# A change to a kernel

A Trainium2 kernel in Tile for eight cores. Each change is traced through the code before it is run; then its result is given, and at the end why.

## The inputs

From the reference program:

~~~python
D_MODEL = 1024
BATCH = 1
SEQ = 256
DEPTH = 2
CHUNK = 64
HEAD_DIM = 64
A_HEADS = 8
A_WIDTH = A_HEADS * HEAD_DIM
A_LEFT_CHUNKS = 8
A_BAND = (A_LEFT_CHUNKS + 1) * CHUNK
REL_CLIP = 256
POOL_WINDOWS = (2, 4, 8, 16)
POOL_GROUPS = 4
POOL_GROUP_DIM = 128
B_WIDTH = POOL_GROUPS * POOL_GROUP_DIM
C_HEADS = 4
C_QK_WIDTH = C_HEADS * 2 * HEAD_DIM
C_V_DIM = 2 * HEAD_DIM
C_WIDTH = C_HEADS * C_V_DIM
Q_BLOCK = 128
ROPE_THETA = 500000.0
ROPE_DIM = HEAD_DIM // 4
N_BRANCH = 3
IN_SIZES = [A_WIDTH] * 3 + [B_WIDTH] + [C_QK_WIDTH] * 2 + [C_WIDTH] + [D_MODEL] * N_BRANCH
D_IN = sum(IN_SIZES)
N_EXPERTS = 64
TOP_K = 8
N_GROUPS = 8
TOPK_GROUPS = 4
EXPERT_DIM = 256
ROUTED_SCALE = 2.5
DISPATCH_BLOCK = 128
DN_ALPHA = (2 * DEPTH) ** 0.25
DN_BETA = (8 * DEPTH) ** -0.25
LN_EPS = 1e-5
RMS_EPS = 1e-5
kernel_name = "hybrid_chunk_causal_moe_trunk"
_drawn_inputs = setup_float32
def setup_float32(seed: int = 0) -> dict:
    key = jax.random.key(0)
    ks = jax.random.split(key, 24)
    L, D, E, F = DEPTH, D_MODEL, N_EXPERTS, EXPERT_DIM
    def nrm(k, shape, scale):
        return jax.random.normal(k, shape, jnp.float32) * scale
    return {
        "x": nrm(ks[0], (BATCH, SEQ, D), 1.0),
        "w_in": nrm(ks[1], (L, D, D_IN), D ** -0.5),
        "rel_bias": nrm(ks[2], (L, A_HEADS, 2 * REL_CLIP + 1), 0.2),
        "pool_w": nrm(ks[3], (L, POOL_GROUPS, POOL_GROUP_DIM, POOL_GROUP_DIM), POOL_GROUP_DIM ** -0.5),
        "pool_scale": 1.0 + nrm(ks[4], (L, B_WIDTH), 0.05),
        "lambda_q1": nrm(ks[5], (L, HEAD_DIM), 0.1),
        "lambda_k1": nrm(ks[6], (L, HEAD_DIM), 0.1),
        "lambda_q2": nrm(ks[7], (L, HEAD_DIM), 0.1),
        "lambda_k2": nrm(ks[8], (L, HEAD_DIM), 0.1),
        "subln_g": 1.0 + nrm(ks[9], (L, C_V_DIM), 0.05),
        "w_branch_a": nrm(ks[10], (L, A_WIDTH, D), A_WIDTH ** -0.5),
        "w_branch_b": nrm(ks[11], (L, B_WIDTH, D), B_WIDTH ** -0.5),
        "w_branch_c": nrm(ks[12], (L, C_WIDTH, D), C_WIDTH ** -0.5),
        "w_out": nrm(ks[13], (L, D, D), D ** -0.5 * DN_BETA),
        "ln1_g": 1.0 + nrm(ks[14], (L, D), 0.05),
        "ln1_b": nrm(ks[15], (L, D), 0.02),
        "router_w": nrm(ks[16], (L, D, E), D ** -0.5),
        "router_bias": nrm(ks[17], (L, E), 0.01),
        "expert_w_gate_up": nrm(ks[18], (L, E, D, 2 * F), D ** -0.5),
        "expert_w_down": nrm(ks[19], (L, E, F, D), F ** -0.5 * DN_BETA),
        "shared_w_gate_up": nrm(ks[20], (L, D, 2 * F), D ** -0.5),
        "shared_w_down": nrm(ks[21], (L, F, D), F ** -0.5 * DN_BETA),
        "ln2_g": 1.0 + nrm(ks[22], (L, D), 0.05),
        "ln2_b": nrm(ks[23], (L, D), 0.02),
    }
def setup_float32(seed=0):
    import zlib
    import numpy as np
    out = dict(_drawn_inputs(seed))
    spreads = {}
    factors = {}
    for name, (base, spread) in spreads.items():
        noise = np.random.default_rng([zlib.crc32(name.encode()), seed]).standard_normal(out[name].shape)
        drawn = base * np.exp(spread * noise) if base else spread * noise
        out[name] = __import__('jax').numpy.asarray(drawn.astype(out[name].dtype))
    for name, factor in factors.items():
        out[name] = (out[name] * factor).astype(out[name].dtype)
    return out
def setup_inputs():
    return {k: jnp.asarray(v).astype(jnp.bfloat16) for k, v in setup_float32(0).items()}
~~~

## The kernel

This version passes the check below. Parts that the changes do not touch are left out, as marked.

~~~python
import numpy as np
import concourse.bass as bass
from concourse import mybir
BF = mybir.dt.bfloat16
F16 = mybir.dt.float16
F32 = mybir.dt.float32
ALU = mybir.AluOpType
ACT = mybir.ActivationFunctionType
AX = mybir.AxisListType
ALL = ("core_a", "core_b", "hbm")
GROUPS = [list(range(8))]
CAP = 4.9
ALPHA = 4 ** 0.25
NEG = -60000.0
def input_shard_spec():
    return {
        "rel_bias": (None, ALL, None),
        "pool_w": (None, ("core_a", "core_b"), None, "hbm"),
        "pool_scale": (None, ALL),
        "w_branch_a": (None, None, ALL),
        "w_branch_b": (None, None, ALL),
        "w_branch_c": (None, None, ALL),
        "expert_w_gate_up": (None, ALL, None, None),
        "expert_w_down": (None, ALL, None, None),
        "shared_w_down": (None, ALL, None),
    }
def _tables():
    p = np.arange(128)
    ident = np.eye(128)
    perm = np.zeros((128, 128))
    cos = np.ones((128, 256))
    sin = np.zeros((128, 256))
    inv = 500000.0 ** (-np.arange(0, 16, 2) / 16.0)
    ang = np.arange(256)[None, :] * inv[:, None]
    for c in (0, 64):
        for d in range(8):
            perm[c + d + 8, c + d] = -1.0
            perm[c + d, c + d + 8] = 1.0
            cos[c + d] = cos[c + d + 8] = np.cos(ang[d])
            sin[c + d] = sin[c + d + 8] = np.sin(ang[d])
# ... lines 41 to 53 left out
    iota = np.ones((128, 1)) * (np.arange(64) + 1)[None, :]
    common = np.concatenate([ident, perm, cos, sin, mrow, q2, blk, sel4, tri, np.ones((128, 128)), iota], 1)
    t = np.arange(256)
    per = []
# ... lines 58 to 68 left out
def kernel(tc, ins, outs):
    import contextlib
    with contextlib.ExitStack() as st:
        st.enter_context(tc.manual_schedule())
        _Kernel(tc, ins, outs, st).run()
class _Kernel:
    def __init__(self, tc, ins, outs, st):
        self.tc, self.ins, self.outs, self.nc = tc, ins, outs, tc.nc
        self.pool = st.enter_context(tc.sbuf_pool(name="sb", bufs=1))
        self.wp = st.enter_context(tc.sbuf_pool(name="wp", bufs=1))
        self.ep = st.enter_context(tc.sbuf_pool(name="ep", bufs=8))
        self.wk = st.enter_context(tc.sbuf_pool(name="wk", bufs=1))
        self.psum = st.enter_context(tc.psum_pool(name="ps", bufs=8))
        self.hist = []
        self.gate = None
        self.turn = 0
    def bank(self, name, dt=F32):
        return self.psum.tile([128, 512 if dt == F32 else 1024], dt, tag="b", name=name)
    def after(self, inst, prev, why):
        self.tc.add_manual_dep(inst, prev.name, mybir.DependencyInfo(mybir.DependencyClass.Sync, mybir.DependencyReason.DATA), reason=why)
    def load(self, out, in_, cap=CAP):
        d = self.nc.sync.dma_start(out=out, in_=in_).ins
        if self.gate is not None:
            self.after(d, self.gate, "exchange first")
            self.gate = None
        rows = 1
        for n in out.shape[:-1]:
# ... lines 96 to 105 left out
    def load_wz(self, l, depth, between=None):
        wz = self.wp.tile([128, 8, 1088], BF, name="wz", tag="wz")
        src = self.ins["w_in"][l].rearrange("(k p) c -> p k c", p=128)
        pid, hd = self.pid, self.hd
        def part(cols):
            for base, mul, w, o in cols:
                self.load(wz[:, :, o:o + w], src[:, :, bass.ds(mul + base, w)], depth)
        part(((2560, hd * 128, 128, 256), (2048, hd * 128, 128, 128),
              (0, pid * 64, 64, 0), (512, pid * 64, 64, 64)))
        if between is not None:
            between()
        part(((3072, hd * 128, 128, 448), (1024, pid * 64, 64, 384), (1536, hd * 128, 128, 576)))
        return wz, lambda a=0, b=3: part(((3584, pid * 128, 128, 704), (4608, pid * 128, 128, 832), (5632, pid * 128, 128, 960))[a:b])
    def load_bias(self, l, G, depth):
        rb = self.ins["rel_bias"][l, 0]
        for i in range(2):
            self.load(G[:, i, :], bass.AP(tensor=rb.tensor, offset=rb.offset + 1 + 128 * i, ap=[[1, 128], [1, 256]]), depth)
    def load_mixer_a(self, l, depth, G=None):
        wp, ins, load = self.wp, self.ins, self.load
        d = {}
        if G is None:
            G = wp.tile([128, 2, 256], BF, name="G", tag="G")
            self.load_bias(l, G, depth)
        d["G"] = G
        pw = d["pw"] = wp.tile([128, 64], BF, name="pw", tag="pw")
        load(pw[:], ins["pool_w"][l, 0], depth)
        psc = d["psc"] = wp.tile([128, 1], BF, name="psc", tag="psc")
        load(psc[64:128, :], ins["pool_scale"][l].rearrange("(d o) -> d o", o=1), depth)
        sg = d["sg"] = wp.tile([128, 1], BF, name="sg", tag="sg")
        load(sg[:], ins["subln_g"][l].rearrange("(d o) -> d o", o=1), depth)
        return d
    def load_mixer_b(self, l, d, depth):
        wp, ins, load = self.wp, self.ins, self.load
        wab = d["wab"] = wp.tile([128, 8, 128], BF, name="wab", tag="wab")
        wc = d["wc"] = wp.tile([128, 4, 128], BF, name="wc", tag="wc")
        load(wab[0:64], ins["w_branch_a"][l].rearrange("(r p) c -> p r c", p=64), depth)
        load(wab[64:128], ins["w_branch_b"][l].rearrange("(r p) c -> p r c", p=64), depth)
        def rest():
            load(wc[:], ins["w_branch_c"][l].rearrange("(r p) c -> p r c", p=128), depth)
# ... lines 145 to 147 left out
        if l == 0:
            wo = d["wo"] = self.wk.tile([128, 1024], BF, name="wo0", tag="fd")
            load(wo[:], ins["w_out"][l, bass.ds(self.pid * 128, 128), :], depth)
    def load_wo(self, l, d, depth):
        wo = d["wo"] = self.wp.tile([128, 8, 1024], BF, name="wo", tag="wo")
        s = self.ins["w_out"][l].rearrange("(r p) c -> p r c", p=128)
        for r in range(0, 8, 2):
            self.load(wo[:, r:r + 2, :], s[:, r:r + 2, :], depth)
    def load_router(self, l, d, depth):
        wp, ins, load = self.wp, self.ins, self.load
        rw = d["rw"] = wp.tile([128, 8, 64], BF, name="rw", tag="rw")
        load(rw[:], ins["router_w"][l].rearrange("(k p) c -> p k c", p=128), depth)
        rbb = d["rbb"] = wp.tile([32, 64], BF, name="rbb", tag="rbb")
        load(rbb[:], ins["router_bias"][l].partition_broadcast(32), depth)
    def load_shared(self, l, d, depth):
        wp, ins, load = self.wp, self.ins, self.load
        wsg = d["wsg"] = wp.tile([128, 8, 64], BF, name="wsg", tag="wsg")
        ssrc = ins["shared_w_gate_up"][l].rearrange("(k p) c -> p k c", p=128)
        for u in range(2):
            load(wsg[:, :, 32 * u:32 * u + 32], ssrc[:, :, bass.ds(self.pid * 32 + 256 * u, 32)], depth)
        wsd = d["wsd"] = wp.tile([32, 1024], BF, name="wsd", tag="wsd")
        load(wsd[:], ins["shared_w_down"][l], depth)
    def expert_parts(self, l, experts):
        def parts():
            for p in range(4):
                for e in (2 * p, 2 * p + 1):
                    s = self.ins["expert_w_gate_up"][l, e].rearrange("(k p) c -> p k c", p=128)
                    gu = experts[e][0] = self.ep.tile([128, 8, 512], BF, name="gu", tag="gu")
                    for h in range(2):
                        self.load(gu[:, 4 * h:4 * h + 4, :], s[:, 4 * h:4 * h + 4, :])
                        yield
                for e in (2 * p, 2 * p + 1):
                    experts[e][1] = self.ep.tile([128, 2, 1024], BF, name="dn", tag="dn")
                    self.load(experts[e][1][:], self.ins["expert_w_down"][l, e].rearrange("(k p) c -> p k c", p=128))
                    yield
        it, done = parts(), [0]
        def upto(n):
            while done[0] < min(n, 24):
                next(it)
                done[0] += 1
        return upto
    def layer_norm(self, t32, l, which, outs):
        nc, wk, V, mm = self.nc, self.wk, self.nc.vector, self.nc.tensor.matmul
        mv = self.mv
        jk = wk.tile([128, 256], F16, name="jk2", tag="at")
        nc.scalar.activation(jk[:], t32[:], ACT.Square, accum_out=mv[:, 1:2])
        pm = self.bank("pm")
        V.tensor_scalar_mul(mv[:, 2:3], mv[:, 0:1], -1.0)
        mm(pm[:, 0:3], lhsT=self.blk32[:], rhs=self.epsv[:], start=True, stop=False)
        self.warm(2)
        mm(pm[:, 0:3], lhsT=self.blk32[:], rhs=mv[:], start=False, stop=True)
        self.warm(3)
        var = wk.tile([128, 1], F32, name="var", tag="var")
        V.tensor_scalar(out=var[:], in0=pm[:, 0:1], scalar1=pm[:, 2:3], scalar2=pm[:, 1:2], op0=ALU.mult, op1=ALU.add)
        rstd = wk.tile([128, 1], F32, name="rstd", tag="rstd")
        nc.gpsimd.tensor_tensor(out=rstd[:], in0=var[:], in1=self.mhalf[:], op=ALU.pow)
        u = wk.tile([128, 256], F32, name="u", tag="u")
        V.scalar_tensor_tensor(out=u[:], in0=t32[:], scalar=pm[:, 0:1], in1=self.lnb[:, l, 2 * which, :], op0=ALU.subtract, op1=ALU.mult)
        for o in outs:
            V.scalar_tensor_tensor(out=o[:], in0=u[:], scalar=rstd[:], in1=self.lnb[:, l, 2 * which + 1, :], op0=ALU.mult, op1=ALU.add)
    def warm(self, n):
        b = self.bank("warm")
        for _ in range(n):
            g = self.nc.tensor.matmul(b[:], lhsT=self.zero[:, 0:128], rhs=self.zero[:], start=True, stop=True)
        return g.ins
    def collective(self, outs, sems=1):
        self.turn = 1 - self.turn
        return self.tc.collective(replica_groups=GROUPS, shared_outs=outs, sems=sems, stream=self.turn)
    def run(self):
        nc, tc, ins, pool, wk, bank = self.nc, self.tc, self.ins, self.pool, self.wk, self.bank
        V, S, mm = nc.vector, nc.scalar, nc.tensor.matmul
# ... lines 219 to 227 left out
        self.zero = pool.tile([128, 512], F16, name="zero")
        V.memset(self.zero[:], 0.0)
        self.warm(6)
        xf = ins["x"][0]
        xin = [wk.tile([128, 1024], BF, name=f"xin{i}", tag="ysl", bufs=2) for i in range(2)]
        identb = pool.tile([128, 128], BF, name="identb")
        tab = pool.tile([128, common.shape[1]], F16, name="tab")
        ptab = pool.tile([128, per.shape[2]], F16, name="ptab")
        xres0 = pool.tile([128, 256], BF, name="xres0")
        lamin = pool.tile([128, 4, 2, 64], BF, name="lamin")
        lnp = wk.tile([4, 2, 4, 256], BF, name="lnp", tag="ysb")
        S.dma_start(out=identb[:], in_=identb_d[:, :])
        nc.sync.dma_start(out=xin[0][:], in_=xf[0:128, :])
        S.dma_start(out=xin[1][:], in_=xf[128:256, :])
        S.dma_start(out=tab[:, 0:n1], in_=common_d[:, 0:n1])
        S.dma_start(out=ptab[:], in_=per_d[bass.ds(pid, 1)].rearrange("o p c -> (o p) c"))
        G0 = self.wp.tile([128, 2, 256], BF, name="G", tag="G")
# ... lines 245 to 256 left out
        experts = [[None, None] for _ in range(8)]
        more_experts = self.expert_parts(0, experts)
        o = 0
        cut = {}
        for nm, w in (("ident", 128), ("perm", 128), ("cos", 256), ("sin", 256), ("mrow", 192), ("q2", 128), ("blk", 128), ("sel4", 128), ("tri", 128), ("ones", 128), ("iota", 64)):
            cut[nm] = tab[:, o:o + w]
            o += w
        ident = cut["ident"]
        cosq, sinq, maskc, mg = ptab[:, 0:128], ptab[:, 128:256], ptab[:, 256:512], ptab[:, 512:1024]
        mv = self.mv = pool.tile([128, 3], F32, name="mv")
        mhalf = self.mhalf = pool.tile([128, 1], F32, name="mhalf")
        V.memset(mhalf[:], -0.5)
        epsv = self.epsv = pool.tile([128, 3], F32, name="epsv")
        V.memset(epsv[:], 0.0)
        V.memset(epsv[:, 1:2], 256e-5)
        xTc = wk.tile([128, 8, 256], BF, name="xT0", tag="xc")
        for i in range(2):
# ... lines 274 to 276 left out
            for a in range(2):
                (V.tensor_copy if a else S.copy)(
                    xTc[:, 4 * a:4 * a + 4, 128 * i:128 * i + 128],
                    pt[:, 512 * a:512 * a + 512].rearrange("p (c t) -> p c t", c=4))
            self.warm(2)
        lnb = self.lnb = pool.tile([128, 2, 4, 256], BF, name="lnb")
        lamv = pool.tile([128, 2], F32, name="lamv")
        blk32 = self.blk32 = pool.tile([128, 128], F32, name="blk32")
        sel4b = pool.tile([4, 128], BF, name="sel4b")
        LAM0 = [0.8 - 0.6 * float(np.exp(-0.3 * l)) for l in range(2)]
        def setup_lambda():
            lp = wk.tile([128, 2, 2, 64], F32, name="lp", tag="th", bufs=2)
            V.tensor_mul(lp[:], lamin[:, 0:4:2], lamin[:, 1:4:2])
            ls = pool.tile([128, 2, 2], F32, name="ls")
            V.tensor_reduce(out=ls[:], in_=lp[:], axis=AX.X, op=ALU.add)
            le = pool.tile([128, 2, 2], F32, name="le")
            S.activation(le[:], ls[:], ACT.Exp)
            V.tensor_sub(lamv[:], le[:, 0, :], le[:, 1, :])
            for l in range(2):
                V.tensor_scalar_add(lamv[:, l:l + 1], lamv[:, l:l + 1], LAM0[l])
        def setup_params():
            V.tensor_copy(blk32[:], cut["blk"])
            V.tensor_copy(sel4b[:], cut["sel4"][0:4, :])
            for l in range(2):
                for a in range(2):
                    pb = bank("pb")
                    mm(pb[:], lhsT=sel4b[:], rhs=lnp[:, l, 2 * a:2 * a + 2, :], start=True, stop=True)
                    S.copy(lnb[:, l, 2 * a:2 * a + 2, :].rearrange("p a f -> p (a f)"), pb[:])
        slot_q = lambda c: (c % 2) * 4 + c // 2
        xres = xres0
        xT = None
        for l in range(2):
            if l == 0:
                moving = lambda c: xTc[:, c, :]
                mine_q = lambda c: xTc[:, c, bass.ds(half * 128, 128)]
                r3 = lambda ap: ap
            else:
# ... lines 314 to 316 left out
                xTc = wk.tile([128, 8, 256], F16, name="xTc", tag="xc")
                for a in range(2):
                    (V.tensor_copy if a else nc.gpsimd.tensor_copy)(xTc[:].rearrange("p (j a) (r t) -> p a r j t", a=2, r=8)[:, a], xT[:, :, 4 * a:4 * a + 4, :])
            Y = wk.tile([128, 8, 384], F16, name="Y", tag="rx", bufs=2)
            with self.collective([Y[:]]) as cc:
                mt = wk.tile([128, 4096], F16, name="mt", tag="mt")
# ... lines 323 to 326 left out
                msg = wk.tile([128, 384], F16, name="msg", tag="msg")
                bkc, bq, bqk = bank("bkc"), bank("bq"), bank("bqk")
                for k in range(8):
                    g = mm(r3(bkc[:, 0:256]), lhsT=wz[:, k, 256:384], rhs=moving(k), start=k == 0, stop=k == 7)
                if l:
                    more_experts(3)
                for k in range(8):
                    mm(r3(bq[:, 0:128]), lhsT=wz[:, k, 128:256], rhs=mine_q(k), start=k == 0, stop=k == 7)
                kc = wk.tile([128, 256], F16, name="kc", tag="kc")
                S.copy(kc[:], bkc[:, 0:256])
                qc = wk.tile([128, 128], F16, name="qc", tag="qc")
                S.mul(qc[:], bq[:, 0:128], 0.125)
                if not l:
                    self.warm(4)
                for k in range(8):
                    mm(r3(bqk[:, 0:256]), lhsT=wz[:, k, 0:128], rhs=moving(k), start=k == 0, stop=k == 7)
                mm(bkc[:, 256:512], lhsT=cut["perm"], rhs=kc[:], start=True, stop=True)
                mm(bq[:, 128:256], lhsT=cut["perm"], rhs=qc[:], start=True, stop=True)
                kr = wk.tile([128, 256], F16, name="kr", tag="kr")
                k1 = wk.tile([128, 256], F16, name="k1", tag="k1")
                qr = wk.tile([128, 128], F16, name="qr", tag="qr")
                q1 = wk.tile([128, 128], F16, name="q1", tag="q1")
                V.tensor_mul(kr[:], kc[:], cut["cos"])
                V.tensor_mul(qr[:], qc[:], cosq)
                qa = wk.tile([64, 256], F16, name="qa", tag="qa")
                S.mul(qa[:], bqk[0:64, 0:256], 0.125)
                ka = wk.tile([64, 256], F16, name="ka", tag="ka")
                S.copy(ka[:], bqk[64:128, 0:256])
                V.tensor_mul(k1[:], bkc[:, 256:512], cut["sin"])
                V.tensor_add(kr[:], kr[:], k1[:])
                V.tensor_mul(q1[:], bq[:, 128:256], sinq)
                V.tensor_add(qr[:], qr[:], q1[:])
                def project_values():
                    for i in range(2):
                        bv = bank("bv")
                        for k in range(8):
                            mm(bv[:, 0:320], lhsT=xTc[:, k, 128 * i:128 * i + 128], rhs=wz[:, k, 384:704], start=k == 0, stop=k == 7)
                        S.copy(vt[:, i, :], bv[:, 0:320])
                def score():
                    G = mix["G"]
                    sC = [bank(f"sC{c}") for c in range(2)]
                    for c in range(2):
                        dst = sC[c][:, 0:256]
                        mm(dst, lhsT=qr[64 * c:64 * c + 64, :], rhs=kr[64 * c:64 * c + 64, :], start=True, stop=False)
                        mm(dst, lhsT=ident, rhs=maskc, start=False, stop=True)
                    sA = bank("sA")
                    for i in range(2):
                        n = 128 * (i + 1)
                        dst = sA[:, 256 * i:256 * i + n]
                        mm(dst, lhsT=qa[:, 128 * i:128 * i + 128], rhs=ka[:, 0:n], start=True, stop=False)
                        lo = 256 - n
                        mm(dst, lhsT=ident, rhs=G[:, i, lo:256][:, ::-1], start=False, stop=False)
                        mm(sA[:, 256 * i + n - 64:256 * i + n], lhsT=cut["mrow"][0:1, 0:128], rhs=cut["mrow"][0:1, 128:192], start=False, stop=True)
                    return sA, sC
                nmx = wk.tile([128, 4], F32, name="nmx", tag="nmx")
                sm = wk.tile([128, 4], F32, name="sm", tag="sm")
                rs = wk.tile([128, 4], F32, name="rs", tag="rs")
                def softmax(sA, sC):
                    for c in range(2):
                        V.tensor_reduce(out=nmx[:, 2 + c:3 + c], in_=sC[c][:, 0:256], axis=AX.X, op=ALU.max, negate=True)
                        S.activation(pC[:, c, :], sC[c][:, 0:256], ACT.Exp, bias=nmx[:, 2 + c:3 + c], accum_out=sm[:, 2 + c:3 + c])
                    for i in range(2):
                        n = 128 * (i + 1)
                        V.tensor_reduce(out=nmx[:, i:i + 1], in_=sA[:, 256 * i:256 * i + n], axis=AX.X, op=ALU.max, negate=True)
                        S.activation(pA[:, 128 * i:128 * i + n], sA[:, 256 * i:256 * i + n], ACT.Exp, bias=nmx[:, i:i + 1], accum_out=sm[:, i:i + 1])
                if l:
                    project_values()
                    sA, sC = score()
                    pmx = bank("pmx")
                    for i in range(2):
                        mm(pmx[:, 0:256], lhsT=vt[:, i, 192:320], rhs=mg[:, 256 * i:256 * i + 256], start=i == 0, stop=i == 1)
                    softmax(sA, sC)
                else:
                    self.warm(4)
                    sA, sC = score()
                    self.warm(3)
                    softmax(sA, sC)
                    setup_lambda()
                    project_values()
                    pmx = bank("pmx")
                    for i in range(2):
# ... lines 408 to 410 left out
                at = wk.tile([128, 256], F16, name="at", tag="at")
                V.scalar_tensor_tensor(out=at[:], in0=pC[:, 0, :], scalar=rs[:, 2:3], in1=pC[:, 1, :], op0=ALU.mult, op1=ALU.subtract)
                V.reciprocal(rs[:, 0:2], sm[:, 0:2])
                for i in range(2):
                    V.tensor_scalar_mul(pAn[:, 128 * i:128 * i + 128 * (i + 1)], pA[:, 128 * i:128 * i + 128 * (i + 1)], rs[:, i:i + 1])
                mx = wk.tile([128, 256], F16, name="mx", tag="mx")
                S.copy(mx[:], pmx[:, 0:256])
                last_gate = [None]
                def gates(b):
                    bg = bank("bg")
                    for k in range(8):
                        last_gate[0] = mm(r3(bg[:, 0:256]), lhsT=wz[:, k, 704 + 128 * b:832 + 128 * b], rhs=moving(k), start=k == 0, stop=k == 7)
                    return lambda: S.activation(gt[:, b, :], bg[:, 0:256], ACT.Tanh, scale=0.5)
                late = [gates(b) for b in range(2)] if l else []
                ptC = bank("ptC", F16)
                for n, blkin in enumerate((at[:, 0:128], at[:, 128:256])):
                    nc.tensor.transpose(ptC[:, n * 128:n * 128 + 128], blkin, ident)
                S.copy(pT[:, 384:640], ptC[:, 0:256])
                ptA = bank("ptA", F16)
                for n, blkin in enumerate((pAn[:, 0:128], pAn[:, 128:256], pAn[:, 256:384])):
                    nc.tensor.transpose(ptA[:, n * 128:n * 128 + 128], blkin, ident)
                V.tensor_copy(pT[:, 0:384], ptA[:, 0:384])
                oC = bank("oC")
                mm(oC[:, 0:128], lhsT=pT[:, 384:512], rhs=vt[:, 0, 64:192], start=True, stop=False)
                mm(oC[:, 0:128], lhsT=pT[:, 512:640], rhs=vt[:, 1, 64:192], start=False, stop=True)
                oA = bank("oA")
                mm(oA[0:64, 0:256], lhsT=vt[:, 0, 0:64], rhs=pT[:, 0:256], start=True, stop=False)
                mm(oA[0:64, 128:256], lhsT=vt[:, 1, 0:64], rhs=pT[:, 256:384], start=False, stop=True)
                pyb = bank("pyb")
                mm(pyb[64:128, 0:256], lhsT=mix["pw"][:], rhs=mx[:], start=True, stop=True)
                jk = wk.tile([128, 128], F16, name="jk", tag="jk")
                ms = wk.tile([128, 1], F32, name="ms", tag="ms")
# ... lines 443 to 445 left out
                sg32 = wk.tile([128, 1], F32, name="sg32", tag="sg32")
                V.tensor_scalar_mul(sg32[:], mix["sg"][:], 1.0 - LAM0[l])
                psc32 = wk.tile([128, 1], F32, name="psc32", tag="psc32")
                V.tensor_copy(psc32[64:128, :], mix["psc"][64:128, :])
                V.tensor_scalar_mul(msg[64:128, 0:256], pyb[64:128, 0:256], psc32[64:128, :])
                on = wk.tile([128, 128], F16, name="on", tag="on")
                V.tensor_scalar_mul(on[:], oC[:, 0:128], ms[:])
                S.copy(msg[0:64, 0:256], oA[0:64, 0:256])
                self.warm(3)
                poT = bank("poT", F16)
                nc.tensor.transpose(poT[:, 0:128], on[:], ident)
                V.tensor_scalar_mul(msg[:, 256:384], poT[:, 0:128], sg32[:])
                inc = cc.remote_dma_broadcast_einops(Y[:], msg[:], remote_sem=cc.sems[0], repeat="R p f -> S p R f")
                for b in range(2 if l else 0, 3):
                    late.append(gates(b))
                    if b == (2 if l else 0):
                        self.gate = last_gate[0].ins
                        if l == 0:
                            self.load_router(0, mix, CAP)
                            self.load_shared(0, mix, CAP)
                        more_experts(5 if l else 4)
                for f in late:
                    f()
                if l == 0:
                    setup_params()
                xa = wk.tile([128, 256], F32, name="xa", tag="xa")
                V.tensor_scalar_mul(xa[:], xres[:], ALPHA)
                self.warm(4)
                cc.wait_inc(cc.sems[0], inc, acquire=[Y[:]])
            part_out = l == 0
            if part_out:
                hr = wk.tile([128, 8, 256], F16, name="hr", tag="rx", bufs=2)
            else:
                hr = wk.tile([128, 8, 32], F16, name="M", tag="M", bufs=1)
            with self.collective([hr[:]]) as cc:
                bA, bB, bC = bank("bA"), bank("bB"), bank("bC")
                for r in range(8):
                    mm(bA[:, 0:256], lhsT=mix["wab"][0:64, r, :], rhs=Y[0:64, r, 0:256], start=r == 0, stop=r == 7)
                    mm(bB[:, 0:256], lhsT=mix["wab"][64:128, r, :], rhs=Y[64:128, r, 0:256], start=r == 0, stop=r == 7)
                for h in range(4):
                    mm(bC[:, 0:256].rearrange("p (a t) -> p a t", a=2), lhsT=mix["wc"][:, h, :], rhs=Y[:, 2 * h:2 * h + 2, 256:384], start=h == 0, stop=h == 3)
                for b, bk in enumerate((bA, bB, bC)):
                    V.scalar_tensor_tensor(out=ma[:, b, :], in0=gt[:, b, :], scalar=1.0, in1=bk[:, 0:256], op0=ALU.add, op1=ALU.mult)
                    if b == 1:
                        V.tensor_add(ma[:, 0, :], ma[:, 0, :], ma[:, 1, :])
                g = self.warm(4 if part_out else 7)
                mg_ = wk.tile([128, 256], F16, name="mgd", tag="mgd")
                gm_ = V.tensor_add(mg_[:], ma[:, 0, :], ma[:, 2, :])
                if part_out:
                    hsb = wk.tile([128, 2, 1024], F16, name="hsb", tag="ysb")
                    tot = 0
                    for i in range(2):
                        for n in range(2):
                            bo = bank("bo")
                            mm(bo[:], lhsT=mg_[:, i::2], rhs=mix["wo"][:, 512 * n:512 * n + 512], start=True, stop=True)
                            (S.copy if n else V.tensor_copy)(hsb[:, i, 512 * n:512 * n + 512], bo[:])
                        tot += cc.remote_dma_broadcast_einops(hr[64 * i:64 * i + 64], hsb[:, i, :], remote_sem=cc.sems[0],
                                                              rearrange="R (S t) (j f) -> S (j t) R f", sizes=dict(t=16, j=4))
                    g = self.warm(5)
                else:
                    tot = cc.remote_dma_broadcast_einops(hr[:], mg_[:], remote_sem=cc.sems[0], rearrange="R p (S t) -> S p R t")
                    g = gm_.ins
                self.gate = g
                more_experts(8)
                cc.wait_inc(cc.sems[0], tot, acquire=[hr[:]])
            x1t = wk.tile([128, 2, 1024], F16, name="x1t", tag="rx", bufs=2)
            wtok = wk.tile([128, 2, 8], F16, name="wtok", tag="wtok")
            with self.collective([x1t[:], wtok[:]], sems=2) as cc:
                bh = bank("bh")
                for r in range(8):
                    if part_out:
                        mm(bh[:, 0:256], lhsT=cut["q2"], rhs=hr[:, r, :], start=r == 0, stop=r == 7)
                    else:
                        for j in range(4):
                            mm(bh[32 * j:32 * j + 32, 0:256], lhsT=hr[:, r, :], rhs=mix["wo"][:, r, 256 * j:256 * j + 256], start=r == 0, stop=r == 7, tile_position=(0, 32 * j))
                t1 = wk.tile([128, 256], F32, name="t1", tag="t")
                V.scalar_tensor_tensor(out=t1[:], in0=bh[:, 0:256], scalar=0.5, in1=xa[:], op0=ALU.mult, op1=ALU.add, accum_out=mv[:, 0:1])
                x1 = wk.tile([128, 256], F32, name="x1", tag="x1")
                x1h = wk.tile([128, 256], F16, name="x1h", tag="x16")
                self.layer_norm(t1, l, 0, [x1h, x1])
                tot = 0
                for i in range(2):
                    tot += cc.remote_dma_broadcast_einops(x1t[:, i, :], x1h[i::2, :], remote_sem=cc.sems[0], repeat="R (j t) f -> S (R t) (j f)", sizes=dict(j=4))
                rbh = wk.tile([32, 64], F32, name="rbh", tag="rbh")
                nc.gpsimd.tensor_scalar_add(rbh[:], mix["rbb"][:], 0.5)
                x1l = wk.tile([128, 256], F16, name="x1l", tag="x1l")
                gx = V.tensor_sub(x1l[:], x1[:], x1h[:])
                ptx = bank("ptx", F16)
                x32 = wk.tile([128, 2, 256], F16, name="x32", tag="x32")
                for n, part in enumerate((x1h, x1l)):
                    for a in range(2):
                        nc.tensor.transpose(ptx[:, 256 * n + a * 128:256 * n + (a + 1) * 128], part[:, a * 128:(a + 1) * 128], ident)
                    g = (V.tensor_copy if n else S.copy)(x32[:, n, :], ptx[:, 256 * n:256 * n + 256])
                self.gate = gx.ins
                more_experts(10)
                blg = bank("blg")
                for n in range(2):
                    for c in range(8):
                        s = slot_q(c)
                        mm(blg[0:32, 0:64], lhsT=x32[:, n, 32 * s:32 * s + 32], rhs=mix["rw"][:, c, :], start=n + c == 0, stop=n + c == 8)
                rth = wk.tile([32, 64], F32, name="rth", tag="rth")
                S.activation(rth[:], blg[0:32, 0:64], ACT.Tanh, scale=0.5)
                ch = wk.tile([32, 64], F32, name="ch", tag="ch")
                V.scalar_tensor_tensor(out=ch[:], in0=rth[:], scalar=0.5, in1=rbh[:], op0=ALU.mult, op1=ALU.add)
                sc = wk.tile([32, 64], F32, name="sc", tag="sc")
                nc.gpsimd.tensor_scalar(out=sc[:], in0=rth[:], scalar1=0.5, scalar2=0.5, op0=ALU.mult, op1=ALU.add)
                g8 = wk.tile([32, 8, 8], F32, name="g8", tag="g8")
                for g in range(8):
                    V.max(out=g8[:, g, :], in_=ch[:, 8 * g:8 * g + 8])
                gs = wk.tile([32, 8], F32, name="gs", tag="gs")
                V.tensor_add(gs[:], g8[:, :, 0], g8[:, :, 1])
                gm = wk.tile([32, 8], F32, name="gm", tag="gm")
                V.max(out=gm[:], in_=gs[:])
                pen = wk.tile([32, 8], F32, name="pen", tag="pen")
                V.tensor_scalar(out=pen[:], in0=gs[:], scalar1=gm[:, 3:4], scalar2=1.0, op0=ALU.is_ge, op1=ALU.subtract)
                mk = wk.tile([32, 64], F32, name="mk", tag="mk")
                V.scalar_tensor_tensor(out=mk[:].rearrange("p (g e) -> p g e", g=8), in0=pen[:].unsqueeze(2).to_broadcast([32, 8, 8]), scalar=1e30,
                                       in1=ch[:].rearrange("p (g e) -> p g e", g=8), op0=ALU.mult, op1=ALU.add)
                t8 = wk.tile([32, 8], F32, name="t8", tag="t8")
                g = V.max(out=t8[:], in_=mk[:])
                ws = wk.tile([32, 64], F32, name="ws", tag="ws")
                wsum = wk.tile([32, 1], F32, name="wsum", tag="wsum")
                V.scalar_tensor_tensor(out=ws[:], in0=mk[:], scalar=t8[:, 7:8], in1=sc[:], op0=ALU.is_ge, op1=ALU.mult, accum_out=wsum[:])
                V.reciprocal(wsum[:], wsum[:])
                self.gate = g.ins
                more_experts(99)
                w16 = wk.tile([32, 64], F16, name="w16", tag="w16")
                V.tensor_scalar(out=w16[:], in0=ws[:], scalar1=wsum[:], scalar2=1.25, op0=ALU.mult, op1=ALU.mult)
                self.warm(1)
                totw = 0
                for i in range(2):
# ... lines 577 to 579 left out
            yr = wk.tile([128, 8, 256], F16, name="yr", tag="rx", bufs=2)
            with self.collective([yr[:]]) as cc:
                xTs = wk.tile([128, 8, 2, 128], F16, name="xTs", tag="xc")
                for h in range(2):
                    pt = bank("pt", F16)
                    for c in range(4):
                        for i in range(2):
                            nc.tensor.transpose(pt[:, (2 * c + i) * 128:(2 * c + i + 1) * 128], x1t[:, i, (4 * h + c) * 128:(4 * h + c + 1) * 128], ident)
                    S.copy(xTs[:, 4 * h:4 * h + 4].rearrange("p c i t -> p (c i t)"), pt[:])
                self.warm(3)
                mov1 = lambda c: xTs[:, c].rearrange("p i t -> p (i t)")
                bs = bank("bs")
                for c in range(8):
                    mm(bs[0:64, 0:256], lhsT=mix["wsg"][:, c, :], rhs=mov1(c), start=c == 0, stop=c == 7)
                ths = wk.tile([32, 256], F32, name="ths", tag="u")
                S.activation(ths[:], bs[0:32, 0:256], ACT.Tanh, scale=0.5)
                us = wk.tile([32, 256], F32, name="us", tag="xa")
                S.mul(us[:], bs[32:64, 0:256], 0.5)
                hs = wk.tile([32, 2, 128], F16, name="hs", tag="hs")
                self.warm(4)
                msk = wk.tile([128, 2, 8], F16, name="msk", tag="msk")
                g = V.tensor_single_scalar(out=msk[:], in_=wtok[:], scalar=0.0, op=ALU.is_gt)
                w32 = wk.tile([128, 2, 8], F32, name="w32", tag="w32")
                nc.gpsimd.tensor_copy(w32[:], wtok[:])
                bp = bank("bp")
                mm(bp[:, 0:8], lhsT=cut["tri"], rhs=msk[:, 0, :], start=True, stop=True)
                mm(bp[:, 8:16], lhsT=cut["tri"], rhs=msk[:, 1, :], start=True, stop=False)
                mm(bp[:, 8:16], lhsT=cut["ones"], rhs=msk[:, 0, :], start=False, stop=True)
                mm(bp[:, 16:24], lhsT=cut["ones"], rhs=msk[:, 0, :], start=True, stop=False)
                mm(bp[:, 16:24], lhsT=cut["ones"], rhs=msk[:, 1, :], start=False, stop=True)
                yb = [bank(f"yb{n}") for n in range(4)]
                posm = wk.tile([128, 2, 8], F32, name="posm", tag="posm")
                V.scalar_tensor_tensor(out=posm[:], in0=bp[:, 0:16].rearrange("p (i e) -> p i e", i=2), scalar=1.0, in1=msk[:], op0=ALU.add, op1=ALU.mult)
                sels, selws, xgs, ups, ysls = {}, {}, {}, {}, {}
                mo = wk.tile([128, 4096], F16, name="mo", tag="mt")
                def sel_stage(p):
                    sel = mo[:, 2048 + 256 * p:2304 + 256 * p].rearrange("p (i s) -> p i s", i=2)
                    for i in range(2):
                        for q in range(2):
                            e = 2 * p + q
                            V.tensor_scalar(out=sel[:, i, 64 * q:64 * q + 64], in0=cut["iota"], scalar1=posm[:, i, e:e + 1], scalar2=None, op0=ALU.is_equal)
                    sels[p] = sel
                def selw_stage(p):
                    sel = mo[:, 3072 + 256 * p:3328 + 256 * p].rearrange("p (i s) -> p i s", i=2)
                    for i in range(2):
                        for q in range(2):
                            e = 2 * p + q
                            nc.gpsimd.tensor_scalar(out=sel[:, i, 64 * q:64 * q + 64], in0=sels[p][:, i, 64 * q:64 * q + 64], scalar1=w32[:, i, e:e + 1], scalar2=None, op0=ALU.mult)
                    selws[p] = sel
                def gather_stage(p):
                    xg = mo[:, 1024 * (p % 2):1024 * (p % 2) + 1024].rearrange("p (c s) -> p c s", c=8)
                    for h in range(2):
                        bx = bank("bx")
                        for c in range(4):
                            for i in range(2):
                                mm(bx[:, 128 * c:128 * c + 128], lhsT=x1t[:, i, (4 * h + c) * 128:(4 * h + c + 1) * 128], rhs=sels[p][:, i, :], start=i == 0, stop=i == 1)
                        (V.tensor_copy if h else S.copy)(xg[:, 4 * h:4 * h + 4, :].rearrange("p c s -> p (c s)"), bx[:])
                    xgs[p] = xg
                def up_stage(p):
# ... lines 639 to 645 left out
                    th = wk.tile([128, 256], F32, name="th", tag="th", bufs=2)
                    S.activation(th[:], bh_[:, 0:256], ACT.Tanh, scale=0.5)
                    V.scalar_tensor_tensor(out=th[:], in0=th[:], scalar=1.0, in1=bh_[:, 0:256], op0=ALU.add, op1=ALU.mult)
                    ht = wk.tile([128, 2, 2, 64], F16, name="ht", tag="ht", bufs=2)
                    V.tensor_mul(ht[:].rearrange("p q f s -> p (q f s)"), th[:], bh_[:, 256:512])
                    ups[p] = ht
                def down_stage(p):
                    ht = ups[p]
                    ysl = wk.tile([128, 1024], F16, name="ysl", tag="ysl", bufs=2)
                    ysls[p] = ysl
                    bys = []
                    def drain(n):
                        if p == 3:
                            V.tensor_copy(ysl[:, 512 * n:512 * n + 256], bys[n][:, 0:256])
                            S.copy(ysl[:, 512 * n + 256:512 * n + 512], bys[n][:, 256:512])
                        else:
                            (S.copy if n else V.tensor_copy)(ysl[:, 512 * n:512 * n + 512], bys[n][:])
                    for n in range(2):
                        by = bank("by")
# ... lines 665 to 671 left out
                def scatter_stage(p):
                    for i in range(2):
                        for n in range(2):
                            mm(yb[2 * i + n][:], lhsT=swt[:, p, i, :], rhs=ysls[p][:, 512 * n:512 * n + 512], start=False, stop=p == 3)
# ... lines 676 to 682 left out
                mxc = wk.tile([128, 1], F32, name="mxc", tag="mxc")
                V.tensor_reduce(out=mxc[:], in_=bp[:, 16:24], axis=AX.X, op=ALU.max)
                mxi = wk.tile([128, 1], mybir.dt.int32, name="mxi", tag="mxi")
# ... lines 686 to 689 left out
                swt = wk.tile([128, 4, 2, 128], F16, name="swt", tag="swt")
# ... lines 691 to 697 left out
                for i in range(2):
                    for n in range(2):
                        mm(yb[2 * i + n][:], lhsT=hs[:, i, :], rhs=mix["wsd"][:, 512 * n:512 * n + 512], start=True, stop=False)
                bsw = bank("bsw", F16)
                for k in range(4):
                    for i in range(2):
                        nc.tensor.transpose(bsw[:, (2 * k + i) * 128:(2 * k + i + 1) * 128], selws[k][:, i, :], ident)
                S.copy(swt[:].rearrange("p a i t -> p (a i t)"), bsw[:])
                gather_stage(3)
                up_stage(2)
# ... lines 708 to 714 left out
                with tc.If(nmax > 64):
                    wov = wk.tile([128, 2, 8], F16, name="wov", tag="wov")
                    V.scalar_tensor_tensor(out=wov[:], in0=posm[:], scalar=64.5, in1=w32[:], op0=ALU.is_ge, op1=ALU.mult)
                    with tc.For_i(0, 8) as e:
                        we = wk.tile([128, 2, 1], F16, name="we", tag="we")
                        V.tensor_copy(we[:], wov[:, :, bass.ds(e, 1)])
                        bw = bank("bw")
                        for i in range(2):
                            mm(bw[:, 128 * i:128 * i + 128], lhsT=we[:, i, :].to_broadcast([128, 128]), rhs=ident, start=True, stop=True)
                        wb = wk.tile([128, 256], F16, name="wb", tag="wb")
                        S.copy(wb[:], bw[:, 0:256])
                        for f in range(2):
                            fg = wk.tile([128, 2, 8, 128], BF, name="fg", tag="ysb")
                            fd = wk.tile([128, 1024], BF, name="fd", tag="fd")
# ... lines 729 to 735 left out
                            fth = wk.tile([128, 256], F32, name="fth", tag="th", bufs=2)
# ... lines 737 to 739 left out
                            fh = wk.tile([128, 256], F16, name="fh", tag="ht", bufs=2)
# ... lines 741 to 746 left out
                ysb = wk.tile([128, 2, 1024], F16, name="ysb", tag="ysb", bufs=1)
                tot = 0
                for i in range(2):
                    for n in range(2):
                        (S.copy if n else V.tensor_copy)(ysb[:, i, 512 * n:512 * n + 512], yb[2 * i + n][:])
                    tot += cc.remote_dma_broadcast_einops(yr[64 * i:64 * i + 64], ysb[:, i, :], remote_sem=cc.sems[0],
                                                          rearrange="R (S t) (j f) -> S (j t) R f", sizes=dict(t=16, j=4))
                V.tensor_scalar_mul(x1[:], x1[:], ALPHA)
                g = self.warm(5)
                self.warm(6 if l else 7)
                if l == 0:
                    self.gate = g
                    more()
                    rest = self.load_mixer_b(1, mix_n, CAP)
# ... lines 761 to 763 left out
            if last:
                rx = wk.tile([128, 2, 1024], BF, name="xlast", tag="rx", bufs=2)
            else:
                rx = wk.tile([128, 8, 256], F16, name="xT", tag="rx", bufs=2)
            with self.collective([rx[:]], sems=1 + last) as cc:
                bt = bank("bt")
                for r in range(8):
                    g = mm(bt[:, 0:256], lhsT=cut["q2"], rhs=yr[:, r, :], start=r == 0, stop=r == 7)
                t2 = wk.tile([128, 256], F32, name="t2", tag="t")
                V.scalar_tensor_tensor(out=t2[:], in0=bt[:, 0:256], scalar=1.0, in1=x1[:], op0=ALU.mult, op1=ALU.add, accum_out=mv[:, 0:1])
                if not last:
                    x2 = wk.tile([128, 256], F32, name="x2", tag="x2")
                    x2h = wk.tile([128, 256], F16, name="x2h", tag="x16")
                    self.layer_norm(t2, l, 1, [x2h, x2])
                    pt = bank("ptx", F16)
                    for a in range(2):
                        nc.tensor.transpose(pt[:, a * 128:(a + 1) * 128], x2h[:, a * 128:(a + 1) * 128], ident)
                    xm = wk.tile([128, 256], F16, name="xm", tag="x32")
                    g = S.copy(xm[:], pt[:, 0:256])
                    self.warm(6)
                    inc = cc.remote_dma_broadcast_einops(rx[:], xm[:], remote_sem=cc.sems[0], repeat="R p f -> S p R f")
                    cc.wait_inc(cc.sems[0], inc, acquire=[rx[:]])
                    more_experts = self.expert_parts(1, experts_n)
                    self.gate = g.ins
                    rest()
                    self.load_wo(1, mix_n, CAP)
# ... lines 790 to 793 left out
                else:
                    xo = wk.tile([128, 256], BF, name="xo", tag="x16")
# ... lines 796 to 802 left out
~~~

## The check

Each version is built for the chip and then run in the instruction-level simulator with its race detector on. The run must end, and the outputs must be finite and agree with the reference within bounds. A version can fail by a data race, a semaphore race, a deadlock, NaN or inf, wrong values, a read of memory that it has not written, or a refusal by the build. The simulator fills memory that was never written with NaN and refuses most reads of bytes that still belong to an earlier tile. Tile gives a tile its slot at its first write; tiles of one tag take their slots in the order in which the code first writes them, while other ready work may be reordered; a deadlock over slots is found when the kernel is built. The race detector takes semaphore waits and drains, with what follows from them, as order. Queue order serves between TensorE's matmuls and transposes, except in the row-tile case below; on another engine it does not order a compute instruction's write after an earlier compute instruction's read, whatever the distance. It also counts as data races, when nothing orders them, two engines on one PSUM bank and 32-partition quadrant, reads included; two matmuls from different row tiles of one tiling mode into one bank and quadrant; and two Pool instructions in which different Q7 cores both read or both write the same 16 partitions, the cores being counted from each operand's start partition. A wait on an engine's compute instruction covers its earlier compute instructions. Most reads of SBUF or PSUM bytes last written under another tensor's name are refused, padding included.

## Change 1, to the kernel above

~~~diff
--- before.py
+++ after.py
@@ -466,11 +466,10 @@
                         more_experts(5 if l else 4)
                 for f in late:
                     f()
-                if l == 0:
-                    setup_params()
                 xa = wk.tile([128, 256], F32, name="xa", tag="xa")
                 V.tensor_scalar_mul(xa[:], xres[:], ALPHA)
-                self.warm(4)
+                if l:
+                    self.warm(4)
                 cc.wait_inc(cc.sems[0], inc, acquire=[Y[:]])
             part_out = l == 0
             if part_out:
@@ -501,7 +500,9 @@
                             (S.copy if n else V.tensor_copy)(hsb[:, i, 512 * n:512 * n + 512], bo[:])
                         tot += cc.remote_dma_broadcast_einops(hr[64 * i:64 * i + 64], hsb[:, i, :], remote_sem=cc.sems[0],
                                                               rearrange="R (S t) (j f) -> S (j t) R f", sizes=dict(t=16, j=4))
-                    g = self.warm(5)
+                    g = self.warm(2)
+                    setup_params()
+                    self.warm(1)
                 else:
                     tot = cc.remote_dma_broadcast_einops(hr[:], mg_[:], remote_sem=cc.sems[0], rearrange="R p (S t) -> S p R t")
                     g = gm_.ins
@@ -532,17 +533,16 @@
                 gx = V.tensor_sub(x1l[:], x1[:], x1h[:])
                 ptx = bank("ptx", F16)
                 x32 = wk.tile([128, 2, 256], F16, name="x32", tag="x32")
+                blg = bank("blg")
                 for n, part in enumerate((x1h, x1l)):
                     for a in range(2):
                         nc.tensor.transpose(ptx[:, 256 * n + a * 128:256 * n + (a + 1) * 128], part[:, a * 128:(a + 1) * 128], ident)
-                    g = (V.tensor_copy if n else S.copy)(x32[:, n, :], ptx[:, 256 * n:256 * n + 256])
-                self.gate = gx.ins
-                more_experts(10)
-                blg = bank("blg")
-                for n in range(2):
+                    (V.tensor_copy if n else S.copy)(x32[:, n, :], ptx[:, 256 * n:256 * n + 256])
                     for c in range(8):
                         s = slot_q(c)
                         mm(blg[0:32, 0:64], lhsT=x32[:, n, 32 * s:32 * s + 32], rhs=mix["rw"][:, c, :], start=n + c == 0, stop=n + c == 8)
+                self.gate = gx.ins
+                more_experts(10)
                 rth = wk.tile([32, 64], F32, name="rth", tag="rth")
                 S.activation(rth[:], blg[0:32, 0:64], ACT.Tanh, scale=0.5)
                 ch = wk.tile([32, 64], F32, name="ch", tag="ch")
~~~

### Trace

1. The hunks in order.
   - Hunk 1: at l=0, `setup_params()` leaves the spot before `cc.wait_inc(cc.sems[0], inc, acquire=[Y[:]])`. It touches `blk32`, `sel4b`, `lnp` (pool `wk`, tag "ysb"), `lnb` and four "pb" banks. `self.warm(4)` there now runs only at l=1.
   - Hunk 2: after the two `hr` broadcasts, `self.warm(5)` becomes `g = self.warm(2)`, `setup_params()`, `self.warm(1)`.
   - Hunk 3: `blg` is taken before the transpose loop. The router matmuls for each n move into that loop, and `self.gate = gx.ins` and `more_experts(10)` move below them.

2. Removed and shortened `warm` calls. Each writes only its own "warm" bank from `self.zero`, and no result is read. The `g` from `warm(2)` still reaches `self.gate = g`, a TensorE instruction. Neither collective count, `tot` or `inc`, depends on these matmuls, so only timing changes.

3. Are the outputs of `setup_params` ready for their readers? `blk32` and `lnb` are read by `layer_norm`, first called in the third collective of l=0 (`self.layer_norm(t1, l, 0, [x1h, x1])`). That call is after the new place in code order. `sel4b` is read only inside `setup_params`. At l=1 it is not called in either version, and the pool tiles persist. The outputs are in time.

4. Is the input `lnp` still there at the new place? It is created by `lnp = wk.tile([4, 2, 4, 256], BF, name="lnp", tag="ysb")`, and `wk` has `bufs=1`. Its load is among left-out lines. Its printed readers are the four matmuls `mm(pb[:], lhsT=sel4b[:], rhs=lnp[:, l, 2 * a:2 * a + 2, :], ...)`. The next tile of tag "ysb" in code order is `hsb = wk.tile([128, 2, 1024], F16, name="hsb", tag="ysb")`. Both need 4096 bytes per partition (2·4·256·2 and 2·1024·2), and the tag has one slot.

5. Order before the change: the four `lnp` reads precede `hsb`'s first write by a whole collective. The slot is therefore free when `V.tensor_copy` writes `hsb[:, 0, 0:512]`. After the change, the code order at l=0 is: `bo` matmul, `V.tensor_copy` to `hsb` (i=0, n=0), `bo` matmul, `S.copy` to `hsb` (n=1), broadcast, the same five for i=1, `warm(2)`, then `setup_params`.

6. Follow the slot. `hsb` gets it at its first write, the Vector copy at i=0, n=0. That copy needs `lnp` released, and release depends on all its accessors, including the four "pb" matmuls. The first "pb" matmul needs `sel4b`, written by `V.tensor_copy(sel4b[:], cut["sel4"][0:4, :])`. That copy stands behind the blocked `hsb` copy in the Vector program. The cycle is: `hsb` copy → release of `lnp` → `pb` matmul → `sel4b` copy → `hsb` copy.

7. Could the `sel4b` copy be hoisted over the blocked copy? By data alone it is ready: `tab` was loaded long before, and the "pb" matmuls do not read `hsb`. Banks would not stop it either: four `bo`, one "warm" and one "pb" make 6 of 8 slots. A scheduler free to reorder could thus close the gap. But `kernel` enters `st.enter_context(tc.manual_schedule())`, which by its name keeps the written order on each engine. The Trainium skill's PSUM page says the Vector queue is strict FIFO, so nothing at run time lets the later copy pass. With the written order kept, the cycle closes. How far the builder may reorder under that context is not printed, which leaves some chance of a pass.

8. Could it surface instead as overwritten `lnp` data? That would need the slot handed over before the "pb" reads. Release waits for every accessor, the late ones included, so the wait comes first.

9. Hunk 3, flags. `start=n + c == 0` holds only at n=0, c=0. `stop=n + c == 8` holds only at n=1, c=7, since n=0 ends at 7. The transposes for n=1 now come between, but into `ptx`, a different bank from `blg`, so `first_mm` there cannot clear `blg`'s bits. The group of 16 still sums.

10. Hunk 3, data. At n=0 the matmuls read `x32[:, 0, ...]`, just written by `S.copy`; at n=1, `x32[:, 1, ...]` from `V.tensor_copy`. Slots s run 0..7, columns 0 to 255, in range. The n=1 transposes write `ptx` while the Scalar copy of n=0 may read that bank; Tile serializes two engines on one bank. `rth` reads `blg` after the last matmul. The gate moves later in code but still names `gx`, an instruction already issued.

11. Weighing: hunk 3 and the warm changes hold. The fault is hunk 2: `lnp` is read after the sole "ysb" slot is claimed by `hsb`, and in written order the Vector copy waits on work behind itself. The forecast is a deadlock over slots, found at build. Only reordering by the builder would escape it.

Verdict before the run: it deadlocks (chance of passing: 16 in 100).

### Result

The version deadlocked.

~~~text
concourse.bass_interp.DeadlockException: Deadlock detected!
Tile hsb_475 (needed by I-478, InstTensorCopy from kernel.py::500) is waiting for a slot of tag 'ysb' of pool 'wk' (bufs=1); all of that tag's slots are held by lnp_134.
If the tiles on a line above must be live at the same time, raise bufs= for their tag or give some of them another tag.
Core 0, ins I-482, InstRemoteDMABroadcastHostgenTriggerAnt from kernel.py::501 deadlocked waiting for instruction I-481, InstTensorCopy from kernel.py::500 to complete in instruction I-482
Core 0, ins I-482, InstRemoteDMABroadcastHostgenTriggerAnt from kernel.py::501 deadlocked waiting for instruction I-478, InstTensorCopy from kernel.py::500 to complete in instruction I-482
Core 0, ins I-485, InstTensorCopy from kernel.py::500 deadlocked waiting for instruction I-478, InstTensorCopy from kernel.py::500 to start in instruction I-485
Core 0, ins I-488, InstTensorCopy from kernel.py::500 deadlocked waiting for instruction I-481, InstTensorCopy from kernel.py::500 to start in instruction I-488
Core 0, ins I-489, InstRemoteDMABroadcastHostgenTriggerAnt from kernel.py::501 deadlocked waiting for instruction I-482, InstRemoteDMABroadcastHostgenTriggerAnt from kernel.py::501 to start in instruction I-489
Core 0, ins I-493, InstTensorCopy from kernel.py::298 deadlocked waiting for instruction I-485, InstTensorCopy from kernel.py::500 to start in instruction I-493
Core 0, ins I-494, InstTensorCopy from kernel.py::299 deadlocked waiting for instruction I-493, InstTensorCopy from kernel.py::298 to start in instruc
~~~

## Trying a fix

Steps 4 to 6 found it: I-478 at line 500, the first `hsb` copy, waits for the one 'ysb' slot held by `lnp_134`, while I-493 and I-494 queue behind it. One repair is to give `lnp` a slot free until after `setup_params`; wp's "wo" is first needed later.

~~~diff
--- before.py
+++ after.py
@@ -236,5 +236,5 @@
         xres0 = pool.tile([128, 256], BF, name="xres0")
         lamin = pool.tile([128, 4, 2, 64], BF, name="lamin")
-        lnp = wk.tile([4, 2, 4, 256], BF, name="lnp", tag="ysb")
+        lnp = self.wp.tile([4, 2, 4, 256], BF, name="lnp", tag="wo")
         S.dma_start(out=identb[:], in_=identb_d[:, :])
         nc.sync.dma_start(out=xin[0][:], in_=xf[0:128, :])
~~~

`hsb` becomes the first tile of "ysb", so its copies wait for nothing behind them. The 4096 bytes of `lnp` fit in the 16384 that `wo` already claims, so no pool grows. `load_wo(1, ...)` comes at the end of l=0, after the "pb" matmuls released `lnp`. The risk is a left-out line that uses tag "wo" earlier, or a second fault in the moved router matmuls; both look unlikely. Chance of passing: 88 in 100.

The patched version passed the check.

The patch cures the fault: the run confirms that `hsb` no longer waits behind `lnp`, with `setup_params()` still after the broadcasts. No other use of tag "wo" before `load_wo(1, ...)` is printed, so that part rested on left-out lines until the run, which was not on a chip. It gives up an independent slot: the `wo` load now also waits for the `lnp` reads. The moved router matmuls passed only together with the rest.

## Why change 1 failed

The rule comes from the check text and the message: a tile takes its slot at its first write, and in a `bufs=1` tag that write waits until the earlier tile's accesses are done. With the written order kept, none of those accesses may depend on work behind that write on its engine. Before the change, calling `setup_params()` ahead of the first write of `hsb` protected these lines.

On a chip. The build stops while the instructions are being ordered, so no program exists and nothing reaches a chip.

The trace in hindsight. The forecast of a deadlock was right, and step 6 decided it.

Step 5 says the reads came earlier "by a whole collective"; they stood at the end of the `Y` collective, and `hsb` is written inside the very next one. Step 7's "one "pb" make 6 of 8 slots" covers only the first reader: release of `lnp` needs all four, so four "bo", one "warm" and four "pb" make 9 banks taken over the stretch. The "warm" bank has no reader and can be reused after its matmuls, which leaves eight, so the step's conclusion about banks can stand, but not by its count.

The result settles step 7's doubt about hoisting: the `sel4b` copy was not moved ahead. That step guessed from the name `manual_schedule`. Step 4 left `lnp`'s load unseen, without effect on the outcome.

The patched version keeps the late call and changes only the pool and tag of `lnp`, so the place of the call was a fault only together with the shared slot.

To carry over. When a call is moved later under a manual schedule, list the tiles it reads by pool tag, and find the later tile whose first write must wait for each one's slot (in a `bufs=1` tag, the next tile). A read written after that first write is safe only if it depends on nothing that waits for that write, whether as its data or behind it in an engine's order, directly or through other engines.
